# A change to a kernel

A Trainium2 kernel in raw Bass. Each change is traced through the code before it is run; then its result is given, and at the end why.

## The inputs

From the reference program:

~~~python
D_MODEL = 1024
BATCH = 1
SEQ = 2048
DEPTH = 1
HEAD_DIM = 64
A_HEADS = 8
B_HEADS = 8
B_KV_HEADS = 2
IDX_HEADS = 4
IDX_DIM = 64
TOPK_MAX = 256
WINDOW = 128
BLOCK = 128
N_BUCKETS = 32
MAX_DISTANCE = 128
D_FF = 3072
CONV_W = 3
LN_EPS = 1e-5
ALPHA = (2 * DEPTH) ** 0.25
BETA = (8 * DEPTH) ** -0.25
A_Q = A_HEADS * HEAD_DIM
A_KV = HEAD_DIM
IDX_Q = IDX_HEADS * IDX_DIM
IDX_K = IDX_DIM
IDX_W = IDX_HEADS
B_Q = B_HEADS * HEAD_DIM
B_KV = B_KV_HEADS * HEAD_DIM
GATE = 2 * D_MODEL
IN_SIZES = (A_Q, A_KV, A_KV, IDX_Q, IDX_K, IDX_W, B_Q, B_KV, B_KV, GATE)
IN_VALUE_SLOTS = (2, 8)
D_IN = sum(IN_SIZES)
SPLIT_POINTS = tuple(int(c) for c in np.cumsum(IN_SIZES)[:-1])
kernel_name = "hybrid_dsa_swa_sink_gated_deepnorm"
_drawn_inputs = setup_inputs
def setup_inputs(seed: int = 0) -> dict:
    key = jax.random.key(seed)
    ks = jax.random.split(key, 16)
    f32 = jnp.float32
    nrm = lambda k, shape, s: jax.random.normal(k, shape, f32) * s
    col_scale = jnp.concatenate([
        jnp.full((n,), BETA if idx in IN_VALUE_SLOTS else 1.0, f32)
        for idx, n in enumerate(IN_SIZES)])
    return {
        "x": nrm(ks[0], (BATCH, SEQ, D_MODEL), 1.0),
        "w_in": nrm(ks[1], (DEPTH, D_MODEL, D_IN), D_MODEL ** -0.5) * col_scale,
        "w_pa": nrm(ks[2], (DEPTH, A_Q, D_MODEL), A_Q ** -0.5 * BETA),
        "w_pb": nrm(ks[3], (DEPTH, B_Q, D_MODEL), B_Q ** -0.5 * BETA),
        "w_o": nrm(ks[4], (DEPTH, D_MODEL, D_MODEL), D_MODEL ** -0.5 * BETA),
        "attn_sinks": nrm(ks[5], (DEPTH, B_HEADS), 0.5),
        "rel_bias": nrm(ks[6], (N_BUCKETS, A_HEADS + B_HEADS), 0.5),
        "ln1_g": 1.0 + nrm(ks[7], (DEPTH, D_MODEL), 0.02),
        "ln1_b": nrm(ks[8], (DEPTH, D_MODEL), 0.02),
        "w_up": nrm(ks[9], (DEPTH, D_MODEL, 2 * D_FF), D_MODEL ** -0.5 * BETA),
        "conv_w": nrm(ks[10], (DEPTH, CONV_W, 2 * D_FF), CONV_W ** -0.5),
        "conv_b": nrm(ks[11], (DEPTH, 2 * D_FF), 0.02),
        "w_down": nrm(ks[12], (DEPTH, D_FF, D_MODEL), D_FF ** -0.5 * BETA),
        "ln2_g": 1.0 + nrm(ks[13], (DEPTH, D_MODEL), 0.02),
        "ln2_b": nrm(ks[14], (DEPTH, D_MODEL), 0.02),
    }
def setup_inputs(seed=0):
    import zlib
    import numpy as np
    out = dict(_drawn_inputs(seed))
    spreads = {}
    factors = {'w_pa': 4.281,
     'w_pb': 3.557,
     'w_o': 2.741,
     'attn_sinks': 29.528,
     'rel_bias': 7.048,
     'ln1_g': 7.754,
     'ln1_b': 8.184,
     'conv_b': 8.0,
     'ln2_g': 7.512,
     'ln2_b': 7.876}
    for name, (base, spread) in spreads.items():
        noise = np.random.default_rng([zlib.crc32(name.encode()), seed]).standard_normal(out[name].shape)
        drawn = base * np.exp(spread * noise) if base else spread * noise
        out[name] = __import__('jax').numpy.asarray(drawn.astype(out[name].dtype))
    for name, factor in factors.items():
        out[name] = (out[name] * factor).astype(out[name].dtype)
    return out
~~~

## The kernel

This version passes the check below. Parts that the changes do not touch are left out, as marked.

~~~python
from contextlib import ExitStack
import concourse.bass as bass
from concourse import mybir
ALU = mybir.AluOpType
ACT = mybir.ActivationFunctionType
AX = mybir.AxisListType
F32 = mybir.dt.float32
F32R = mybir.dt.float32r
BF16 = mybir.dt.bfloat16
I32 = mybir.dt.int32
P = 128
SEQ, DM, DH = 2048, 1024, 64
NB = SEQ // P
KT = DM // P
HEADS = 8
# ... lines 16 to 18 left out
DFF = 3072
FT = DFF // P
# ... lines 21 to 27 left out
CH = 512
NCH = SEQ // CH
BAND = 384
class Stage:
# ... lines 32 to 36 left out
    def __exit__(self, *a):
        done = self.ctx.__exit__(*a)
# ... lines 39 to 41 left out
    def sb(self, name, shape, dt):
        return self.ctx.enter_context(self.nc.sbuf_tensor(f"{self.name}_{name}", shape, dt))
    def ps(self, name, shape, dt=F32):
        return self.ctx.enter_context(self.nc.psum_tensor(f"{self.name}_{name}", shape, dt))
# ... lines 46 to 50 left out
def f32(ap):
    return ap.bitcast(F32)
# ... lines 53 to 56 left out
def stage_front(nc, xt, w_idx, w_main, rel, onehot, zt, mask, bands, ident, sca, khh, near, nearq, kva):
    with Stage(nc, "frt") as s:
# ... lines 59 to 61 left out
        M, NA = len(blocks), 5
# ... lines 63 to 69 left out
        def first(name, shape, dt):
            return early.enter_context(nc.sbuf_tensor(f"frt_{name}", shape, dt))
        xr = first("xr", [P, 2, KT, CH], F32)
# ... lines 73 to 106 left out
        S = {n: s.sem(n) for n in names}
# ... lines 108 to 123 left out
        plan = [("x", 0, 0), ("iw", 0, 0), ("x", 0, 1), ("iw", 1, 0), ("x", 1, 0), ("x", 1, 1)]
# ... lines 125 to 287 left out
        def _(act):
            counts = 0
            for op, j, k in plan:
# ... lines 291 to 322 left out
                elif op == "evict":
                    act.wait_ge(S["mm"], j + 1)
                    if j >= RO:
                        act.wait_ge(S[f"st{j % RO}"], 16 * (j // RO))
# ... lines 327 to 336 left out
        def _(dve):
# ... lines 338 to 343 left out
            def low_x(i, h):
                a, kk = i % 2, slice(4 * h, 4 * h + 4)
                dve.wait_ge(S["xhd"], 2 * i + h + 1)
                dve.tensor_tensor(xl[:, a, kk, :], xr[:, a, kk, :], f32(xh[:, a, kk, :]), ALU.subtract).then_inc(S["xld"], 1)
            def low_columns(c, t):
                dve.wait_ge(S["iev"], 3 * c + t + 1)
                if t < 2:
                    even, odd = qst[:, c % 2, 2 * t, :], qst[:, c % 2, 2 * t + 1, :]
                    dve.tensor_tensor(even[DH:P], acc[0:DH, t, :], f32(even[0:DH]), ALU.subtract)
                    dve.tensor_tensor(odd[DH:P], acc[DH:P, t, :], f32(odd[DH:P]), ALU.subtract).then_inc(S["iq"], 1)
                else:
                    cs = slice(c * CH, (c + 1) * CH)
                    dve.wait_ge(S["kz"], 1)
                    dve.tensor_tensor(klo[0:DH, cs], acc[0:DH, t, :], f32(khh[0:DH, cs]), ALU.subtract).then_inc(S["iq"], 1)
            def accumulate(g):
# ... lines 359 to 365 left out
                dve.tensor_scalar(o, rl[:, 0, 0:w], wi[:, n, 0:1], None, ALU.mult).then_inc(S["dd"], 1)
                for h in range(1, IDX_HEADS):
                    dve.wait_ge(S["rd"], IDX_HEADS * g + h + 1)
                    dve.wait_ge(S["dd"], IDX_HEADS * g + h)
                    dve.scalar_tensor_tensor(o, rl[:, h, 0:w], wi[:, n, h:h + 1], o, ALU.mult, ALU.add).then_inc(S["dd"], 1)
# ... lines 371 to 373 left out
            def begin():
# ... lines 375 to 384 left out
                dve.wait_ge(S["dv"], link(dve.tensor_scalar(neg1[:], neg[:], 1.0, None, ALU.mult)))
# ... lines 386 to 390 left out
            def turn(t):
# ... lines 392 to 402 left out
                dve.wait_ge(S["dv"], link(dve.tensor_tensor(dif[:], cnt[:], lim[:], ALU.subtract)))
                dve.wait_ge(S["dv"], link(dve.tensor_tensor(dif[:], dif[:], side[:], ALU.mult)))
# ... lines 405 to 419 left out
            def keep(i):
# ... lines 421 to 426 left out
                dve.wait_ge(S["dv"], link(dve.scalar_tensor_tensor(sel[:, 0:w], rank[:, 0:w], need[:, i:i + 1], eq[:, 0:w], ALU.is_le, ALU.mult)))
                dve.wait_ge(S["dv"], link(dve.tensor_tensor(sel[:, 0:w], sel[:, 0:w], gt[:, 0:w], ALU.add)))
                dve.tensor_scalar(src.bitcast(BF16)[:, 0:w], sel[:, 0:w], -1.0, -NEG, ALU.add, ALU.mult).then_inc(S["mkd"], 1)
# ... lines 430 to 434 left out
            for op, j, k in plan:
                if op == "x" and j < 4:
                    low_x(j, k)
                elif op == "iw":
                    kk = slice(4 * j, 4 * j + 4)
                    dve.wait_ge(S["iwh"], j + 1)
                    dve.tensor_tensor(il[:, kk, :], ir[:, kk, :], f32(ih[:, kk, :]), ALU.subtract).then_inc(S["iwl"], 1)
# ... lines 442 to 446 left out
                elif op == "wt":
                    dve.wait_ge(S["tr"], j + 1)
                    dve.tensor_scalar(wi[:, 4 * j:4 * j + 4, :], acc[:, 3, 0:4 * IDX_HEADS].rearrange("p (n h) -> p n h", n=4),
                                      IDX_HEADS ** -0.5 * DH ** -0.5, None, ALU.mult).then_inc(S["wiv"], 1)
# ... lines 451 to 524 left out
ORDER = "0 w 1 w 2 w 3 w 4 w 5 w 6 w 7 w 8 w 9 w 10 w 11 w 12 w 13 14 w 15 w w"
def stage_rest(nc, zt, mask, sinks, yt, ident, near, nearq, kva, pf, plo, phi, own, y, den, M,
               x_in, w_pa, w_pb, w_o, ln1_g, ln1_b, x1, w_up, conv_w, conv_b, w_down, ln2_g, ln2_b, out):
    with Stage(nc, "rs") as s:
        NQ, PS, LAG = 4, 4, 3
        local = iter(range(NB))
        seq = [(1, next(local)) if o == "w" else (0, int(o)) for o in ORDER.split()]
        index = {b: i for i, b in enumerate(seq)}
        pairs = [2 if kind else n + 1 for kind, n in seq]
        first = [sum(pairs[:b]) for b in range(len(seq) + 1)]
# ... lines 535 to 544 left out
        names = ("lsn", "rnd", "kr", "kdone", "tp", "tpe", "vdone", "bhd", "bl0", "bl1", "c0", "c1", "c2", "cmd", "cst",
                 "lq0", "lq1", "lm0", "lm1", "lm2", "lb0", "lb1", "qr", "qd", "kh", "kd", "vt", "vh", "vd", "sqd", "sqr", "dvl",
                 "mmd", "nm", "q2d", "std", "ex", "ph", "pl", "pv", "eva", "evd", "rc", "yd", "st0", "st1")
        S = {n: s.sem(f"a_{n}") for n in names}
        NQ, TQ, TB, R = 4, CH, 4, 3
        NU = NQ * KT
        NH, TH = 4, CH
        NS = FT
# ... lines 553 to 557 left out
        woh, wor, wol, mh, mf, ml, xr, gb1, yh, yr, yl = (M[n] for n in ("woh", "wor", "wol", "mh", "mf", "ml", "xr", "gb1", "yh", "yr", "yl"))
        ph, pr, pl, sg = ([M[f"{n}{i}"] for i in range(R)] for n in ("ph", "pr", "pl", "sg"))
        acc, ur, uh, ul = ([M[f"{n}{i}"] for i in range(2)] for n in ("acc", "ur", "uh", "ul"))
        xh, xl, hh, hl, dr, dh, dl, c = (M[n] for n in ("xh", "xl", "hh", "hl", "dr", "dh", "dl", "c"))
        gb2, cw, cb, halo = (M[n] for n in ("gb2", "cw", "cb", "halo"))
        names = ("wr", "ws", "yld0", "yld1", "yr", "ys", "pr", "ps", "sgd", "ab", "md", "mr", "mu", "mo", "rd1", "dvl", "gb1",
                 "mhd", "ms1", "pw1", "od1", "gd",
                 "tr", "xhd", "xld", "cl", "gb2", "ul0", "ul1", "uhd", "uld", "dl0", "dl1", "dhd", "dsd", "um", "cs", "cv",
                 "ge", "hm", "hr", "hs", "dm", "da", "ms2", "pw2", "od2", "so0", "so1")
        T = {n: s.sem(n) for n in names}
        wl = [s.sem(f"wl{m}") for m in range(KT)]
        pld, gl = ([s.sem(f"{n}{i}") for i in range(R)] for n in ("pld", "gl"))
# ... lines 570 to 576 stand in the diff
        for q in range(NH):
            for t in range(NS):
                ffn_plan.append(("up", q, t))
# ... lines 580 to 586 left out
        widest = index[0, NB - 1]
        last_block = len(seq) - 1
        done_by = max(index[kind, n] for kind in range(2) for n in range(TQ // P))
        def tops_of(b):
            kind, n = seq[b]
            if kind:
                return [(h, 0) for h in range(0, HEADS, 2)]
            return [(h, c) for h in range(HEADS) for c in range(-(-(n + 1) * P // CH))]
        plan, later, pend = [], [], []
        for b, (kind, n) in enumerate(seq):
            pend.append([("q", b, 0)] + ([("kv", b, 0), ("vt", b, 0)] if kind else [])
# ... lines 598 to 600 left out
        def is_ready(op, b):
            n = seq[b][1]
            if op == "q":
                return b == len(asked) and (not asked or tick > asked[b - 1])
            if op == "kv":
                return n < 2 or nv >= first[index[1, n - 2] + 1]
# ... lines 607 to 613 left out
        while nv < len(steps):
            room, left = [], 2.2
            cur = steps[nl][0] if nl < len(steps) else len(seq)
            for b in range(min(len(seq), cur + NQ)):
                while pend[b] and left > 0.3 and is_ready(pend[b][0][0], b):
                    op, _, x = pend[b].pop(0)
                    if op == "q" or op == "kv":
                        asked[b] = tick
                        plan.append((op, b, x))
# ... lines 623 to 631 left out
                    else:
                        left -= 0.2 + (0.5 if seq[b][0] else min(CH, (seq[b][1] + 1) * P - x[1] * CH) / 1024.0)
            can = nl < len(steps) and not pend[steps[nl][0]] and spread_at[steps[nl][0]] + 1 < tick
            if can:
                plan.append(("logits", *steps[nl]))
                nl += 1
            plan += room[:1]
            if nv < (nl - LAG if can else nl):
                b, i = steps[nv]
                plan.append(("values", b, (i, 0)))
                plan += room[1:2]
                plan.append(("values", b, (i, 1)))
# ... lines 644 to 657 stand in the diff
            later = later[2:]
            tick += 1
        plan += later
        users, where = [], {}
        for op, b, x in plan:
# ... lines 663 to 667 left out
        top_end = [1 + max(top_no[("top", b, x)] for x in tops_of(b)) for b in range(len(seq))]
        q_order = [b for op, b, x in plan if op == "q"]
        assert q_order == list(range(len(seq)))
        @block.sync
        def _(sp):
            def load_queries(b):
                kind, n = seq[b]
                c0 = C_QB if kind else C_QA
# ... lines 676 to 681 left out
                if not kind and n >= 2:
                    if n >= 5:
                        sp.wait_ge(S["std"], first[index[0, n - 3] + 1])
# ... lines 685 to 695 left out
            def load_unit(u):
# ... lines 697 to 703 left out
                for a in range(2):
                    r0 = C_G + a * DM + m * P
                    sp.dma_start(sg[u % R][:, a, :], zt[r0:r0 + P, q * TQ:(q + 1) * TQ]).then_inc(gl[u % R], 16)
            def load_y(q):
                if q:
                    sp.wait_ge(T["ab"], KT * q)
                for a in range(2):
                    sp.dma_start(yr[:, a], yt[a, :, q * TQ:(q + 1) * TQ].rearrange("(k p) t -> p k t", p=P)).then_inc(T[f"yld{a}"], 16)
            def load_res(v):
                sp.dma_start(xr[:, v % TB, :], x_in[v * P:(v + 1) * P, :]).then_inc(x0[v % TB], 16)
            def load_out(m):
                sp.dma_start(wor[:, :, m * P:(m + 1) * P], w_o[:, m * P:(m + 1) * P].rearrange("(k p) f -> p k f", p=P)).then_inc(wl[m], 16)
            def store_mid(q, t):
                v = TB * q + t
                sp.wait_ge(T["od1"], v + 1)
                sp.dma_start(x1[v * P:(v + 1) * P, :], xr[:, t, :]).then_inc(st[t], 16)
# ... lines 720 to 725 left out
            def load_up(k):
                sp.dma_start(ur[k % 2][:], w_up[k % NS]).then_inc(T[f"ul{k % 2}"], 16)
            def load_down(p):
# ... lines 729 to 734 stand in the diff
                    sp.wait_ge(S[f"st{i}"], 16 * sum(1 for b in range(done_by + 1) if b % 2 == i))
                load_y(0)
                load_unit(0)
                sp.wait_ge(S["std"], first[-1])
# ... lines 739 to 741 left out
            sp.dma_start(snk[:], sinks.rearrange("(o h) -> o h", o=1).broadcast_to([P, HEADS])).then_inc(S["lsn"], 16)
# ... lines 743 to 746 left out
            for op, b, x in plan:
                if op == "q" and b + 2 < len(seq):
                    load_queries(b + 2)
                elif op == "vt" and seq[b][1] + 2 < NB:
                    load_near(seq[b][1] + 2)
# ... lines 752 to 765 stand in the diff
                    if q and m == 0:
                        store_mid(q - 1, 0)
                        store_mid(q - 1, 1)
                    if u + R < NU:
# ... lines 770 to 773 left out
                    if q and 2 <= m < 2 + TB:
                        sp.wait_ge(st[m - 2], 16 * q)
                        load_res(TB * q + m - 2)
# ... lines 777 to 787 stand in the diff
            load_up(0)
            sp.wait_ge(T["md"], NU)
            for j in range(3):
                sp.dma_start(cw[:, j], conv_w[j].rearrange("(a t p) -> p a t", p=P, a=2), allow_slow_non_contiguous=True).then_inc(T["cl"], 16)
            sp.dma_start(cb[:], conv_b.rearrange("(a t p) -> p a t", p=P, a=2), allow_slow_non_contiguous=True).then_inc(T["cl"], 16)
            load_up(1)
            store_mid(NQ - 1, 0)
            store_mid(NQ - 1, 1)
            sp.wait_ge(T["uld"], 1)
            load_up(2)
            sp.wait_ge(T["mo"], NB)
# ... lines 799 to 802 left out
            store_mid(NQ - 1, 2)
            store_mid(NQ - 1, 3)
            for t in range(TB):
                sp.wait_ge(st[t], 16 * NQ)
            for i, v in enumerate((ln2_g, ln2_b)):
                sp.dma_start(gb2[:, i, :], v.broadcast_to([P, DM])).then_inc(T["gb2"], 16)
# ... lines 809 to 834 left out
        def _(pool):
# ... lines 836 to 848 left out
            pool.tensor_tensor(blo[:, 0], near[:, 0], f32(bhi[:, 0]), ALU.subtract).then_inc(S["bl0"], 1)
# ... lines 850 to 860 left out
            pool.memset(cms[:, 0:1], 0.0).then_inc(S["c2"], 1)
            pool.wait_ge(S["c2"], 10)
            pool.memset(f32(klb[DH:P, 0:5]), 0.0).then_inc(S["c2"], 1)
# ... lines 864 to 884 stand in the diff
                pool.tensor_tensor(rstd2[:, t:t + 1], mv2[:, t, 1:2], mhalf[:], ALU.pow).then_inc(T["pw2"], 1)
        @block.scalar
        def _(act):
            def round_near(kind):
                if kind:
                    act.wait_ge(S["rnd"], 3)
                act.activation(bhi[:, kind], near[:, kind], ACT.Copy).then_inc(S["bhd"], 1)
            for half in range(2):
                act.activation(khh[half * DH:(half + 1) * DH], kva[0:DH], ACT.Copy).then_inc(S["kr"], 1)
            def queries(b):
                act.wait_ge(S[f"lq{b % 2}"], 32 * (b // 2 + 1))
                if b >= NQ:
                    act.wait_ge(S["std"], first[b - NQ + 1])
                act.activation(qst[:, b % NQ, :], kr[:, b % 2, :], ACT.Copy, scale=SCALE).then_inc(S["qr"], 1)
                act.activation(q2[:, b % NQ, :], kr[:, b % 2, :], ACT.Copy, scale=SCALE).then_inc(S["qr"], 1)
            def window_keys(n):
                act.wait_ge(S[f"lb{n % 2}"], 96 * (n // 2 + 1))
                if n >= 2:
                    act.wait_ge(S["std"], first[index[1, n - 2] + 1])
                act.activation(khb[:, n % 2], kbr[:, n % 2, 0], ACT.Copy)
                act.activation(khb[:, 2 + n % 3], kbr[:, n % 2, 1], ACT.Copy).then_inc(S["kh"], 1)
            def window_values(n):
                act.wait_ge(S["vt"], n + 1)
                if n >= 2:
                    act.wait_ge(S["pv"], first[index[1, n - 2] + 1])
# ... lines 910 to 912 left out
            def exponential(k):
# ... lines 914 to 919 left out
                if k >= PS:
                    act.wait_ge(S["pv"], k - PS + 1)
# ... lines 922 to 924 left out
            def evict(b):
                act.wait_ge(S["pv"], first[b + 1])
                if b >= 2:
                    act.wait_ge(S[f"st{b % 2}"], 16 * (b // 2))
# ... lines 929 to 933 left out
                last.then_inc(S["eva"], 1)
# ... lines 935 to 939 left out
            def weights(u):
                act.wait_ge(pld[u % R], 32 * (u // R + 1))
                act.activation(ph[u % R][:], pr[u % R][:], ACT.Copy).then_inc(T["pr"], 1)
                act.wait_ge(gl[u % R], 32 * (u // R + 1))
                act.activation(sg[u % R][:], sg[u % R][:], ACT.Sigmoid).then_inc(T["sgd"], 1)
            def inputs(q):
                if q:
                    act.wait_ge(T["ab"], KT * q)
                else:
                    act.wait_ge(S["pv"], first[widest + 1])
                for a in range(2):
                    act.wait_ge(T[f"yld{a}"], 16 * (q + 1))
                    act.activation(yh[:, a], yr[:, a], ACT.Copy).then_inc(T["yr"], 1)
            for op, b, x in plan:
# ... lines 954 to 960 left out
                elif op == "kv":
                    window_keys(seq[b][1])
                elif op == "vt":
                    window_values(seq[b][1])
# ... lines 965 to 978 stand in the diff
                    for o in out_at[m] if q == 0 else ():
                        act.wait_ge(wl[o], 16)
                        act.activation(woh[:, :, o * P:(o + 1) * P], wor[:, :, o * P:(o + 1) * P], ACT.Copy).then_inc(T["wr"], 1)
# ... lines 982 to 985 left out
                if q + 1 < NQ:
                    inputs(q + 1)
            def round_up(k):
                act.wait_ge(T[f"ul{k % 2}"], 16 * (k // 2 + 1))
# ... lines 990 to 995 stand in the diff
            def round_x(q, g):
                b, half = g // 2, g % 2
# ... lines 998 to 1000 left out
            def centre(k, a):
# ... lines 1002 to 1004 left out
                act.activation(c[:, k % 2, a, :], up(k, a), ACT.Identity, scale=cw[:, 2, a, k % NS:k % NS + 1],
                               bias=cb[:, a, k % NS:k % NS + 1]).then_inc(T["cs"], 1)
            def gate(k):
# ... lines 1008 to 1012 left out
                act.activation(hh[:, k % RH, :], c[:, k % 2, 0, :], ACT.Copy).then_inc(T["hr"], 1)
# ... lines 1014 to 1016 left out
            act.wait_ge(T["mo"], NB)
# ... lines 1018 to 1034 left out
        def _(dve):
# ... lines 1036 to 1041 left out
            def low_values():
                for t in range(4):
                    dve.wait_ge(S["tpe"], t + 1)
                    src = banks[:, t * CH:(t + 1) * CH].rearrange("p (n c) -> p n c", n=4)
                    dve.tensor_tensor(vlo[:, 4 * t:4 * t + 4, 0:DH], src[:, :, DH:P], f32(vhi[:, 4 * t:4 * t + 4, 0:DH]),
                                      ALU.subtract).then_inc(S["vdone"], 1)
            dve.tensor_copy(bq[:, 0], nearq[:, 0]).then_inc(S["rnd"], 1)
            dve.tensor_copy(idb[:], ident[:]).then_inc(S["cst"], 1)
            dve.tensor_scalar(own[0:HEADS].rearrange("p (h q) -> p h q", h=HEADS),
                              ident[0:HEADS, 0:HEADS].rearrange("p (h o) -> p h o", o=1).broadcast_to([HEADS, HEADS, P]),
                              -1.0, None, ALU.mult).then_inc(S["cst"], 1)
            dve.tensor_copy(bq[:, 1], nearq[:, 1]).then_inc(S["rnd"], 1)
            dve.wait_ge(S["cst"], 2)
            def prepare():
                dve.wait_ge(S["lsn"], 16)
                dve.tensor_copy(near[0:1, 1, 1, :].rearrange("p (h q) -> p h q", h=HEADS),
                                snk[0:1].rearrange("p (h o) -> p h o", o=1).broadcast_to([1, HEADS, P])).then_inc(S["rnd"], 1)
                dve.wait_ge(S["kr"], 1)
                dve.tensor_tensor(klo[0:DH], kva[0:DH], f32(khh[0:DH]), ALU.subtract).then_inc(S["kdone"], 1)
                low_values()
                dve.tensor_copy(idr[:], ident[:]).then_inc(S["cst"], 1)
                dve.tensor_copy(irep[:].rearrange("p (a b) -> p a b", a=4),
                                ident[:].rearrange("p (a b) -> p a b", a=1).broadcast_to([P, 4, P])).then_inc(S["cst"], 1)
                dve.wait_ge(S["bhd"], 2)
                dve.tensor_tensor(blo[:, 1], near[:, 1], f32(bhi[:, 1]), ALU.subtract).then_inc(S["bl1"], 1)
            def top(b, x):
                kind, n = seq[b]
# ... lines 1069 to 1088 left out
            def negmax(b):
                kind, n = seq[b]
                dve.wait_ge(S["sqr"], top_end[b])
                if kind:
# ... lines 1093 to 1095 left out
            def spread(b):
                dve.wait_ge(S["nm"], b + 1)
                src = sq[0:HEADS, where[("spread", b, 0)] % 2, 0:P]
                dve.tensor_tensor(q2[DH:DH + HEADS, b % NQ, :].rearrange("p (h q) -> p h q", h=HEADS),
                                  src.rearrange("p (o q) -> p o q", o=1).broadcast_to([HEADS, HEADS, P]),
                                  own[0:HEADS].rearrange("p (h q) -> p h q", h=HEADS), ALU.mult).then_inc(S["q2d"], 1)
            def evict(b):
                dve.wait_ge(S["pv"], first[b + 1])
                if b >= 2:
                    dve.wait_ge(S[f"st{b % 2}"], 16 * (b // 2))
                oe = ov[:, CH:QW].rearrange("p (a e q) -> p a e q", a=2, e=2)
                for e in range(2):
                    rows = slice(e * DH, (e + 1) * DH)
# ... lines 1109 to 1114 stand in the diff
                ties += 1
                ins.then_inc(T["dvl"], 1)
                dve.wait_ge(T["dvl"], ties)
# ... lines 1118 to 1127 stand in the diff
                dve.wait_ge(T["sgd"], u + 1)
                b = 4 * (q % 2) + 2 * (u % 2)
                for a in range(2):
                    dve.tensor_tensor(sg[u % R][:, a, :], ps[:, b + a, :], sg[u % R][:, a, :], ALU.mult).then_inc(T["gd"], 1)
# ... lines 1132 to 1135 left out
            def low_mix(u):
                m = u % KT
                dve.wait_ge(T["mr"], u + 1)
                dve.tensor_tensor(ml[:, m, :], mf[:, m, :], f32(mh[:, m, :]), ALU.subtract).then_inc(T["mu"], 1)
            def spread_of(o, stat, mv, b, done):
# ... lines 1141 to 1144 left out
                dve.tensor_scalar(mv[:, b, 1:2], mv[:, b, 1:2], EPS, None, ALU.add).then_inc(T[done], 1)
            def moments1(q, t):
                v, o = TB * q + t, xr[:, t, :]
# ... lines 1148 to 1150 left out
                dve.scalar_tensor_tensor(o, o, ALPHA, ps[:, b:b + 2, :].rearrange("p a b -> p (a b)"), ALU.mult, ALU.add).then_inc(T["rd1"], 1)
                dve.wait_ge(T["rd1"], v + 1)
                spread_of(o, stat1, mv1, t, "ms1")
            def norm1(q, t):
                v, o = TB * q + t, xr[:, t, :]
                dve.wait_ge(T["pw1"], v + 1)
                tie(dve.scalar_tensor_tensor(o, o, mv1[:, t, 0:1], gb1[:, 0, :], ALU.subtract, ALU.mult))
                dve.scalar_tensor_tensor(o, o, rstd1[:, t:t + 1], gb1[:, 1, :], ALU.mult, ALU.add).then_inc(T["od1"], 1)
            def low_up(k):
# ... lines 1160 to 1162 left out
                dve.tensor_tensor(ul[k % 2][:], ur[k % 2][:], f32(uh[k % 2][:]), ALU.subtract).then_inc(T["uld"], 1)
            def low_down(p):
                dve.wait_ge(T["dhd"], p + 1)
                dve.tensor_tensor(dl[:, p % 2], dr[:, p % 2], f32(dh[:, p % 2]), ALU.subtract).then_inc(T["dsd"], 1)
            def low_x(q, g):
# ... lines 1168 to 1170 left out
                dve.tensor_tensor(xl[:, dst, b * P:(b + 1) * P], ps[:, g % 4, :].rearrange("p (j f) -> p j f", j=4),
                                  f32(xh[:, dst, b * P:(b + 1) * P]), ALU.subtract).then_inc(T["xld"], 1)
            def conv(k, a):
# ... lines 1174 to 1184 left out
                dve.scalar_tensor_tensor(o[:, 2:TH], src[:, 0:TH - 2], w0, o[:, 2:TH], ALU.mult, ALU.add).then_inc(T["cv"], 1)
            def value(k):
# ... lines 1187 to 1189 left out
                dve.tensor_tensor(g, g, c[:, k % 2, 1, :], ALU.mult).then_inc(T["hm"], 1)
                dve.wait_ge(T["hr"], k + 1)
                dve.tensor_tensor(hl[:, k % RH, :], g, f32(hh[:, k % RH, :]), ALU.subtract).then_inc(T["hs"], 1)
            def add_down(q, g, ch, blocks):
                p = 2 * (q * NG + g) + ch
                for b in blocks:
                    o = acc[q % 2][:, b, ch * CH:(ch + 1) * CH]
                    dve.wait_ge(T["dm"], TB * p + b + 1)
                    if g == 0:
                        dve.scalar_tensor_tensor(o, o, ALPHA, ps[:, 4 + b, :], ALU.mult, ALU.add).then_inc(T["da"], 1)
# ... lines 1200 to 1204 left out
            def norm2(q, b):
# ... lines 1206 to 1208 left out
                dve.scalar_tensor_tensor(o, o, rstd2[:, b:b + 1], gb2[:, 1, :], ALU.mult, ALU.add).then_inc(T["od2"], 1)
# ... lines 1210 to 1216 left out
            for op, b, x in plan:
                kind, n = seq[b]
                if op == "q":
                    dve.wait_ge(S["qr"], 2 * (b + 1))
                    dve.scalar_tensor_tensor(qst[DH:P, b % NQ, :], kr[DH:P, b % 2, :], SCALE, f32(qst[DH:P, b % NQ, :]),
                                             ALU.mult, ALU.subtract).then_inc(S["qd"], 1)
                elif op == "kv":
                    dve.wait_ge(S["kh"], n + 1)
                    dve.tensor_tensor(klb[0:DH, n % 2], kbr[0:DH, n % 2, 0], f32(khb[0:DH, n % 2]), ALU.subtract)
                    dve.tensor_tensor(klb[0:DH, 2 + n % 3], kbr[0:DH, n % 2, 1], f32(khb[0:DH, 2 + n % 3]), ALU.subtract).then_inc(S["kd"], 1)
                elif op == "vt":
                    src = sq[:, where[(op, b, x)] % 2, 0:2 * P].rearrange("p (v g d) -> p v g d", v=2, g=2)
                    dve.wait_ge(S["vh"], n + 1)
                    dve.tensor_tensor(vlb[:, n % 2, :, 0:DH], src[:, 0], f32(vhb[:, n % 2, :, 0:DH]), ALU.subtract)
                    dve.tensor_tensor(vlb[:, 2 + n % 3, :, 0:DH], src[:, 1], f32(vhb[:, 2 + n % 3, :, 0:DH]), ALU.subtract).then_inc(S["vd"], 1)
# ... lines 1232 to 1234 left out
                    negmax(b)
                    if b == 0:
                        prepare()
# ... lines 1238 to 1255 stand in the diff
                    u = KT * q + m
                    if (m > 1 or (m == 1 and q == 0)) and u + 1 < NU:
                        weights(u + 1)
                    for o in out_at[m] if q == 0 else ():
                        dve.wait_ge(T["wr"], o + 1)
                        dve.tensor_tensor(wol[:, :, o * P:(o + 1) * P], wor[:, :, o * P:(o + 1) * P], f32(woh[:, :, o * P:(o + 1) * P]),
# ... lines 1262 to 1272 stand in the diff
                norm1(q, 1)
                if q + 1 < NQ:
                    weights(KT * (q + 1) + 1)
# ... lines 1276 to 1281 left out
                if q + 1 < NQ:
                    weights(KT * (q + 1) + 2)
# ... lines 1284 to 1292 left out
            for op, q, x in ffn_plan:
                if op == "turn":
                    low_x(q, x)
                elif op == "up":
# ... lines 1297 to 1306 left out
                    if q and x < TB:
                        if q == 1 and x == 0:
                            dve.wait_ge(T["gb2"], 32)
# ... lines 1310 to 1314 left out
            for b in range(TB):
# ... lines 1316 to 1319 left out
                dve.scalar_tensor_tensor(o, o, rstd2[:, b:b + 1], gb2[:, 1, :], ALU.mult, ALU.add).then_inc(T["od2"], 1)
        @block.tensor
        def _(pe):
# ... lines 1323 to 1330 left out
            def bank(u):
                r = where[u]
                if r >= 2:
# ... lines 1334 to 1338 left out
                    else:
                        pe.wait_ge(S["vd"], seq[b][1] + 1)
                return r % 2
            def top(b, x):
                kind, n = seq[b]
# ... lines 1344 to 1366 left out
            def operands(b, i):
                kind, n = seq[b]
# ... lines 1369 to 1373 left out
            def logits(b, i):
                kind, n = seq[b]
# ... lines 1376 to 1411 left out
            def values(b, i, g):
                k = first[b] + i
                kind, n = seq[b]
# ... lines 1415 to 1421 left out
                if i == 0 and b:
                    if g == 0:
                        pe.wait_ge(S["eva"], b)
                    else:
                        pe.wait_ge(S["evd"], b)
# ... lines 1427 to 1432 left out
                if g:
                    last.then_inc(S["pv"], 1)
# ... lines 1435 to 1465 left out
            def products(u):
# ... lines 1467 to 1473 left out
                for a in range(2):
                    pe.wait_ge(T["ys"], 2 * q + a + 1)
# ... lines 1476 to 1505 left out
            def fall(q, g, ch, blocks):
# ... lines 1507 to 1510 left out
                if p == 0:
                    pe.wait_ge(T["rd1"], NB)
# ... lines 1513 to 1551 left out
            pe.wait_ge(S["ex"], first[-1])
            for q in range(NQ):
                for m in range(KT):
                    products(KT * q + m)
                if q == 0:
                    pe.wait_ge(S["eva"], len(seq))
                    pe.wait_ge(S["evd"], len(seq))
# ... lines 1559 to 1583 left out
def build(nc, x, xt, w_idx, w_main, w_pa, w_pb, w_o, attn_sinks, rel_bias, ln1_g, ln1_b, w_up, conv_w, conv_b, w_down, ln2_g, ln2_b,
# ... lines 1585 to 1588 left out
    yt = nc.dram_tensor("yt", (2, HEADS * DH, SEQ), F32).ap()
    x1 = nc.dram_tensor("x1", (SEQ, DM), F32).ap()
    turns = ExitStack()
    def alias(*specs):
        held = [turns.enter_context(nc.sbuf_tensor(name, shape, dt)) for name, shape, dt in specs]
        turns.close()
        return held
    with nc.sbuf_tensor("ident", [P, P], F32) as ident:
# ... lines 1597 to 1604 left out
        def place(name, kb, shape, dt):
            if kb:
                turns.enter_context(nc.sbuf_tensor(f"before_{name}", [P, int(256 * kb)], F32))
            M[name] = turns.enter_context(nc.sbuf_tensor(f"m_{name}", shape, dt))
            turns.close()
        M = {}
        for name, kb, shape, dt in [
# ... lines 1612 to 1615 left out
                ("bq", 147.5, [P, 2, HEADS, 2 * P], BF16), ("cm", 155.5, [P, 2 * P], BF16), ("cms", 156, [P, P], BF16),
                ("idb", 156.25, [P, P], BF16), ("idr", 156.5, [P, P], F32R), ("irep", 157.5, [P, CH], BF16),
                ("junk", 159, [P, 2, CH], BF16), ("mx", 161, [P, 2, HEADS, NCH], F32),
# ... lines 1619 to 1627 stand in the diff
                ("sg0", 201.75, [P, 2, CH], F32), ("sg1", 152, [P, 2, CH], F32), ("sg2", 156, [P, 2, CH], F32),
                ("stat1", 160, [P, 4, 2, 6], F32), ("stat2", 160.25, [P, 4, 2, 6], F32), ("mv1", 160.5, [P, 4, 2], F32),
                ("mv2", 160.75, [P, 4, 2], F32), ("rstd1", 161, [P, 4], F32), ("rstd2", 161.25, [P, 4], F32), ("mhalf", 161.5, [P, 1], F32),
                ("yr", 161.75, [P, 2, 4, CH], F32), ("yl", 161.75, [P, 2, 4, CH], F32R), ("yh", 177.75, [P, 2, 4, CH], F32R),
# ... lines 1632 to 1640 stand in the diff
        sca, = alias(("sca", [P, area], F32))
        near, nearq = alias(("near", [P, 2, 2, QW], F32), ("nearq", [P, 2, HEADS, 2 * P], F32))
        pf, = alias(("pf", [P, 4, QW], F32))
        plo, phi, own = alias(("plo", [P, 4, QW], F32R), ("phi", [P, 4, QW], F32R), ("own", [P, QW], F32))
        with nc.sbuf_tensor("area", [P, area], F32):
            khh, = alias(("khh", [P, SEQ], F32R))
            kva, = alias(("kva", [P, SEQ], F32))
            y, den = alias(("y", [P, 2, 4, P], F32), ("den", [P, 2, 4, P], F32))
            with nc.sbuf_tensor("strip", [P, SEQ], F32):
                stage_front(nc, xt, w_idx, w_main, rel_bias, onehot, zt, mask, bands, ident, sca, khh, near, nearq, kva)
                stage_rest(nc, zt, mask, attn_sinks[0], yt, ident, near, nearq, kva, pf, plo, phi, own, y, den, M,
                           x[0], w_pa[0], w_pb[0], w_o[0], ln1_g, ln1_b, x1, w_up[0], conv_w[0], conv_b[0], w_down[0], ln2_g, ln2_b, out[0])
# ... lines 1653 to 1700 left out
~~~

## The check

Each version is built for the chip and then run in the instruction-level simulator with its race detector on. The run must end, and the outputs must be finite and agree with the reference within bounds. A version can fail by a data race, a semaphore race, a deadlock, NaN or inf, wrong values, a read of memory that it has not written, or a refusal by the build. The simulator fills memory that was never written with NaN and refuses most reads of bytes that still belong to an earlier tile.

## Change 1, to the kernel above

~~~diff
--- before.py
+++ after.py
@@ -570,7 +570,8 @@
         x0, st = ([s.sem(f"{n}{i}") for i in range(TB)] for n in ("x0", "st"))
         ax = [[s.sem(f"ax{i}{b}") for b in range(TB)] for i in range(2)]
         NF = TB * (NP - 2)
-        out_at = [(), (), (0,), (1,), (2,), (3,), (4, 5), (6, 7)]
+        out_at = [(), (), (0,), (1, 2), (3,), (4, 5), (6,), (7,)]
+        invert_at = {0: (0, 1), 1: (2, 3), KT + 2: (4,), KT + 3: (5,), KT + 4: (6,), KT + 5: (7,)}
         def up(k, a):
             return ps[:, 2 * (k % 2) + a, :]
         ffn_plan = []
@@ -644,14 +645,15 @@
                 plan += room[2:]
                 nv += 1
                 if i == pairs[b] - 1:
+                    done = [("invert", b, a) for a in range(4)] + [("scale", b, 0)]
+                    if b == len(seq) - 1:
+                        plan += held
                     plan.append(("finish", b, 0))
-                    done = [("invert", b, a) for a in range(4)] + [("scale", b, 0)]
-                    if b == len(seq) - 2:
-                        held = done
-                    elif b == len(seq) - 1:
-                        later += held + done
-                    else:
+                    if b < len(seq) - 3:
                         later += done
+                    elif b == len(seq) - 3:
+                        later += done[:2]
+                        held = done[2:]
             else:
                 plan += room[1:]
             plan += later[:2]
@@ -729,6 +731,10 @@
                 g, ch = p // 2 % NG, p % 2
                 sp.dma_start(dr[:, ch], w_down[g * G * P:(g + 1) * G * P, ch * CH:(ch + 1) * CH]
                              .rearrange("(i p) d -> p i d", p=P)).then_inc(T[f"dl{ch}"], 16)
+            def store_y(b):
+                kind, n = seq[b]
+                sp.wait_ge(S["yd"], b + 1)
+                sp.dma_start(yt[kind, :, n * P:(n + 1) * P].rearrange("(a p) q -> p a q", p=P), y[:, b % 2]).then_inc(S[f"st{b % 2}"], 16)
             def begin_tail():
                 sp.wait_ge(S["std"], first[widest + 1])
                 for i in (0, 1):
@@ -752,14 +758,9 @@
                 elif op == "values" and b == widest and x == (NB - 1, 1):
                     begin_tail()
                 elif op == "scale":
-                    kind, n = seq[b]
-                    sp.wait_ge(S["yd"], b + 1)
-                    sp.dma_start(yt[kind, :, n * P:(n + 1) * P].rearrange("(a p) q -> p a q", p=P), y[:, b % 2]).then_inc(S[f"st{b % 2}"], 16)
-            sp.wait_ge(S["st0"], 16 * NB)
-            sp.wait_ge(S["st1"], 16 * NB)
+                    store_y(b)
+            sp.wait_ge(S["pv"], first[-1])
             load_out(0)
-            for m in range(1, 4):
-                load_out(m)
             for q in range(NQ):
                 for m in range(KT):
                     u = KT * q + m
@@ -777,11 +778,19 @@
                         if q == 2:
                             load_rows(0, m - 2)
                     if q == 0:
-                        if m < 4:
-                            load_out(m + 4)
-                            load_res(m)
-                        elif m < 6:
-                            sp.dma_start(gb1[:, m - 4, :], (ln1_g, ln1_b)[m - 4].broadcast_to([P, DM])).then_inc(T["gb1"], 16)
+                        for o in ((1,), (2, 3), (4,), (5,), (6,), (7,))[m] if m < 6 else ():
+                            load_out(o)
+                        if m == 2:
+                            store_y(last_block - 1)
+                        if m >= 4:
+                            load_res(m - 4)
+                    elif q == 1 and m < 2:
+                        sp.dma_start(gb1[:, m, :], (ln1_g, ln1_b)[m].broadcast_to([P, DM])).then_inc(T["gb1"], 16)
+                    elif q == 1 and m == 6:
+                        store_y(last_block)
+                if q + 2 == NQ:
+                    for i in (0, 1):
+                        sp.wait_ge(S[f"st{i}"], 16 * NB)
                 if q + 1 < NQ:
                     load_y(q + 1)
             sp.wait_ge(T["ab"], NU)
@@ -864,21 +873,26 @@
             pool.wait_ge(S["c2"], 11)
             pool.memset(f32(klb[DH:DH + HEADS]), 1.0).then_inc(S["c2"], 1)
             pool.wait_ge(S["c2"], 12)
+            def scale(b):
+                pool.wait_ge(S["eva"], b + 1)
+                pool.wait_ge(S["evd"], b + 1)
+                pool.wait_ge(S["rc"], 4 * (b + 1))
+                pool.tensor_tensor(y[:, b % 2], y[:, b % 2], den[:, b % 2], ALU.mult).then_inc(S["yd"], 1)
             for op, b, x in plan:
                 if op == "logits":
                     k = first[b] + x
                     pool.wait_ge(S["ph"], k + 1)
                     pool.tensor_tensor(plo[:, k % PS, :], pf[:, k % PS, :], f32(phi[:, k % PS, :]), ALU.subtract).then_inc(S["pl"], 1)
                 elif op == "scale":
-                    pool.wait_ge(S["eva"], b + 1)
-                    pool.wait_ge(S["evd"], b + 1)
-                    pool.wait_ge(S["rc"], 4 * (b + 1))
-                    pool.tensor_tensor(y[:, b % 2], y[:, b % 2], den[:, b % 2], ALU.mult).then_inc(S["yd"], 1)
+                    scale(b)
+            scale(last_block - 1)
             pool.wait_ge(T["mhd"], 1)
             for v in range(NB):
                 t = v % TB
                 pool.wait_ge(T["ms1"], v + 1)
                 pool.tensor_tensor(rstd1[:, t:t + 1], mv1[:, t, 1:2], mhalf[:], ALU.pow).then_inc(T["pw1"], 1)
+                if v == TB - 1:
+                    scale(last_block)
             for v in range(NB):
                 t = v % TB
                 pool.wait_ge(T["ms2"], v + 1)
@@ -965,14 +979,17 @@
                 elif op == "logits":
                     exponential(first[b] + x)
                 elif op == "finish":
+                    if b == last_block:
+                        weights(1)
                     evict(b)
-                    if b == last_block - 1:
+                    if b == last_block - 2:
                         inputs(0)
+                    elif b == last_block - 1:
                         weights(0)
             for q in range(NQ):
                 for m in range(KT):
                     u = KT * q + m
-                    if u + 1 < NU and (m != 1 or q == 0):
+                    if u and u + 1 < NU and (m != 1 or q == 0):
                         weights(u + 1)
                     if q and m == 0:
                         weights(u + 2)
@@ -990,6 +1007,9 @@
                 act.activation(uh[k % 2][:], ur[k % 2][:], ACT.Copy).then_inc(T["uhd"], 1)
             def round_down(p):
                 act.wait_ge(T[f"dl{p % 2}"], 16 * (p // 2 + 1))
+                if p == 0:
+                    for t in range(TB):
+                        act.wait_ge(st[t], 16 * NQ)
                 if p >= 2:
                     act.wait_ge(T["dm"], TB * (p - 1))
                 act.activation(dh[:, p % 2], dr[:, p % 2], ACT.Copy).then_inc(T["dhd"], 1)
@@ -1109,6 +1129,12 @@
                     dve.tensor_copy(den[rows, b % 2, 2:4], oe[DH:P, :, e, :])
                     last = dve.tensor_copy(y[rows, b % 2, 2:4], oe[0:DH, :, e, :])
                 last.then_inc(S["evd"], 1)
+            def invert(b, x):
+                if x < 2:
+                    dve.wait_ge(S["eva"], b + 1)
+                else:
+                    dve.wait_ge(S["evd"], b + 1)
+                dve.reciprocal(den[:, b % 2, x], den[:, b % 2, x]).then_inc(S["rc"], 1)
             ties = 0
             def tie(ins):
                 nonlocal ties
@@ -1118,10 +1144,9 @@
             def weights(u):
                 dve.wait_ge(T["pr"], u + 1)
                 dve.tensor_tensor(pl[u % R][:], pr[u % R][:], f32(ph[u % R][:]), ALU.subtract).then_inc(T["ps"], 1)
-            def inputs(q):
-                for a in range(2):
-                    dve.wait_ge(T["yr"], 2 * q + a + 1)
-                    dve.tensor_tensor(yl[:, a], yr[:, a], f32(yh[:, a]), ALU.subtract).then_inc(T["ys"], 1)
+            def low_rows(q, a):
+                dve.wait_ge(T["yr"], 2 * q + a + 1)
+                dve.tensor_tensor(yl[:, a], yr[:, a], f32(yh[:, a]), ALU.subtract).then_inc(T["ys"], 1)
             def gates(u):
                 q, m = u // KT, u % KT
                 dve.wait_ge(T["ab"], u + 1)
@@ -1238,18 +1263,16 @@
                 elif op == "spread":
                     spread(b)
                 elif op == "finish":
+                    if b == last_block - 1:
+                        low_rows(0, 0)
+                    elif b == last_block:
+                        weights(1)
                     evict(b)
                     if b == last_block - 1:
-                        inputs(0)
+                        low_rows(0, 1)
                         weights(0)
-                    elif b == last_block:
-                        weights(1)
                 elif op == "invert":
-                    if x < 2:
-                        dve.wait_ge(S["eva"], b + 1)
-                    else:
-                        dve.wait_ge(S["evd"], b + 1)
-                    dve.reciprocal(den[:, b % 2, x], den[:, b % 2, x]).then_inc(S["rc"], 1)
+                    invert(b, x)
             dve.memset(mhalf[:], -0.5).then_inc(T["mhd"], 1)
             for q in range(NQ):
                 for m in range(KT):
@@ -1262,11 +1285,14 @@
                                           ALU.subtract).then_inc(T["ws"], 1)
                     if q == 0 or m > 1:
                         gates(u)
+                        for x in invert_at.get(u, ()):
+                            invert(last_block - 1 + x // 4, x % 4)
                         low_mix(u)
                 if q == 0:
                     dve.wait_ge(T["gb1"], 32)
                 if q + 1 < NQ:
-                    inputs(q + 1)
+                    low_rows(q + 1, 0)
+                    low_rows(q + 1, 1)
                 moments1(q, 0)
                 moments1(q, 1)
                 norm1(q, 0)
@@ -1619,9 +1645,9 @@
                 ("mm8", 161.25, [P, 2, HEADS], F32), ("snk", 161.5, [P, HEADS], F32),
                 ("khh", 161.75, [P, SEQ], F32R), ("klo", 169.75, [P, SEQ], F32R), ("vhi", 177.75, [P, NB, P], F32R),
                 ("vlo", 185.75, [P, NB, P], F32R), ("msk", 193.75, [P, 3, SEQ], BF16),
-                ("woh", 0, [P, KT, DM], F32R), ("wor", 32, [P, KT, DM], F32), ("wol", 32, [P, KT, DM], F32R),
+                ("woh", 0, [P, KT, DM], F32R), ("wor", 96, [P, KT, DM], F32), ("wol", 96, [P, KT, DM], F32R),
                 ("mh", 64, [P, KT, CH], F32R), ("mf", 80, [P, KT, CH], F32), ("ml", 80, [P, KT, CH], F32R),
-                ("xr", 96, [P, 4, DM], F32), ("gb1", 112, [P, 2, DM], F32), ("acc0", 120, [P, 4, DM], F32),
+                ("xr", 48, [P, 4, DM], F32), ("gb1", 128, [P, 2, DM], F32), ("acc0", 32, [P, 4, DM], F32),
                 ("ph0", 193.75, [P, 2, 4, P], F32R), ("ph1", 136, [P, 2, 4, P], F32R), ("ph2", 140, [P, 2, 4, P], F32R),
                 ("pr0", 197.75, [P, 2, 4, P], F32), ("pr1", 144, [P, 2, 4, P], F32), ("pr2", 148, [P, 2, 4, P], F32),
                 ("pl0", 197.75, [P, 2, 4, P], F32R), ("pl1", 144, [P, 2, 4, P], F32R), ("pl2", 148, [P, 2, 4, P], F32R),
@@ -1632,9 +1658,9 @@
                 ("xh", 161.75, [P, KT, CH], F32R), ("xl", 177.75, [P, KT, CH], F32R), ("acc1", 84, [P, 4, DM], F32),
                 ("ur0", 136, [P, 2, KT, P], F32), ("uh0", 144, [P, 2, KT, P], F32R), ("ul0", 152, [P, 2, KT, P], F32R),
                 ("ur1", 193.75, [P, 2, KT, P], F32), ("uh1", 0, [P, 2, KT, P], F32R), ("ul1", 8, [P, 2, KT, P], F32R),
-                ("hh", 16, [P, 6, CH], F32R), ("hl", 28, [P, 6, CH], F32R), ("dr", 40, [P, 2, 3, CH], F32),
-                ("dh", 52, [P, 2, 3, CH], F32R), ("dl", 64, [P, 2, 3, CH], F32R), ("c", 76, [P, 2, 2, CH], F32),
-                ("gb2", 100, [P, 2, DM], F32), ("cw", 201.75, [P, 3, 2, FT], F32), ("cb", 202.75, [P, 2, FT], F32),
+                ("hh", 16, [P, 6, CH], F32R), ("hl", 100, [P, 6, CH], F32R), ("dr", 112, [P, 2, 3, CH], F32),
+                ("dh", 48, [P, 2, 3, CH], F32R), ("dl", 64, [P, 2, 3, CH], F32R), ("c", 76, [P, 2, 2, CH], F32),
+                ("gb2", 128, [P, 2, DM], F32), ("cw", 201.75, [P, 3, 2, FT], F32), ("cb", 202.75, [P, 2, FT], F32),
                 ("halo", 203.75, [P, 2, 2, FT, 2], F32)]:
             place(name, kb, shape, dt)
         area = 9600
~~~

### Trace

1. Hunks in the diff's order.
 - `out_at` is respread; new `invert_at` maps u = 0, 1, 10..13 to reciprocals of the last two blocks.
 - Plan: `done` of block len-3 is split, `held` is placed before the last "finish", and the last two blocks have no invert/scale in the plan.
 - SP: new `store_y(b)` (`yd`, `st0/st1`, `y`, `yt`). The wait for all y stores before `load_out(0)` becomes `sp.wait_ge(S["pv"], first[-1])`.
 - SP unit loop: `load_out` is respread, `store_y(30)` is at q=0 m=2, `load_res` is at q=0 m>=4, the `gb1` loads move to q=1 m<2, `store_y(31)` is at q=1 m=6, and the `st0/st1` waits follow q=2.
 - Pool: `scale` becomes a helper, called for block 30 before `mhd` and for block 31 after v=3.
 - ACT: `weights(1)` and `inputs(0)` move; `round_down(0)` waits for `st[t]`.
 - DVE: `invert` helper, `low_rows` in place of `inputs`, inverts in the unit loop.
 - Placement: `wor/wol` 32→96, `xr` 96→48, `gb1` 112→128, `acc0` 120→32, `hl` 100, `dr` 112, `dh` 48, `gb2` 128.

2. Plan. ORDER has 32 entries, so `last_block` = 31. "finish" 29 queues two inverts and holds invert 2, 3 and scale 29; `plan += held` puts those before "finish" 31. Blocks 30 and 31 get 4 inverts each from `invert_at`: `1 + x // 4` over x = 0..7 covers 30 then 31. `rc` reaches 124 after u=1 and 128 after u=13, matching `4 * (b + 1)`. Every u in `invert_at` satisfies `q == 0 or m > 1` (u=10 is q=1, m=2). The counts close.

3. Can `store_y(30)` at q=0 m=2 block SP for ever? It waits for `yd` >= 31, thus Pool `scale(30)`, thus `rc` 124, thus DVE inverts after `gates(0)` and `gates(1)`. DVE needs `T["ab"]` 1 and 2 from PE, with weights(0), (1) already rounded and subtracted. At m=2, DVE wants `wr` 1, and `load_out(0)` went out before the loop. No part of that depends on SP beyond m=2, so this pair moves on.

4. Moved `load_out`. m=0 loads 1, m=1 loads 2, 3, then 4, 5, 6, 7 at m=2..5. ACT and DVE use o=0 at m=2, (1, 2) at m=3, 3 at m=4, (4, 5) at m=5, 6 at m=6, 7 at m=7. Each was issued at a strictly smaller m, so order is kept. DVE and ACT are not starved here.

5. Moved `gb1` loads: who needs them, and when? The only printed consumer wait is in the DVE unit loop, after the m loop of q=0:
 `if q == 0: dve.wait_ge(T["gb1"], 32)`. It precedes `low_rows(1, 0)`, `moments1(0, 0)`, `moments1(0, 1)` and the first `norm1`. Two DMAs of 16 each make 32, so both loads must be issued before DVE can go past q=0.
 Before the change they were issued at q=0, m=4 and 5. Now they sit in `elif q == 1 and m < 2`, at u=8 and u=9.

6. What does SP wait for before reaching the first of them? At the end of q=0, `load_y(1)` waits for `ab` >= 8. PE products 0..7 and their operands come from weights and rows prepared before DVE's `gb1` wait, so nothing in the printed part stops it there.
 Then q=1, m=0, u=8. Directly after `u = KT * q + m` comes
 `if q and m == 0: store_mid(q - 1, 0); store_mid(q - 1, 1)`.
 With q=1 that is `store_mid(0, 0)`: v = 0, `sp.wait_ge(T["od1"], 1)`; then v = 1, `od1` >= 2. The `gb1` DMA stands further down the same iteration, so SP's stream cannot reach it until `od1` is 2. SP's second `gb1` DMA is one trip later still.

7. Who increments `od1`? Only `norm1` in the printed code: `dve.scalar_tensor_tensor(o, o, rstd1[:, t:t + 1], gb1[:, 1, :], ALU.mult, ALU.add).then_inc(T["od1"], 1)`. It reads `gb1`, so the DVE wait is needed. The first `norm1(0, 0)` stands after `dve.wait_ge(T["gb1"], 32)` on the same stream. DVE waits for `gb1` = 32 while it is 0; SP waits for `od1` = 1 while it is 0. Each engine runs its own instruction stream (the Trainium skill's overview), so neither can skip ahead. Could another queue issue `gb1`? The removed lines were the two DMAs that gave exactly 32, and the changed lines are their only replacement. The cycle is complete.

8. Is the end of q=0 reached without an earlier fault? SP at q=0 m=4..7 issues `load_res(0..3)` into `xr` at 48 to 64 KiB. What else lived there during attention is in left-out lines (1612 to 1615), so nothing can be concluded about that overlap, nor about `wor` at 96 to 128.

9. `acc0` at 32 to 48 KiB. The `area` tensor is 9600 × 4 = 38400 bytes, 37.5 KiB, so `y` is at 37.5 to 41.5 and `den` at 41.5 to 45.5, both inside `acc0`. `store_y(31)` at q=1 m=6 reads y slot 1 (39.5 to 41.5). `load_rows(0, m - 2)` at q=2, m=2..5 appears to fill `acc0` (its body is left out), and the `st0/st1` waits come only after that m loop. The Trainium skill's DMA page says the completion semaphore is the ordering an author has, so this looks like a second fault, a write over a store's source. It lies at u=18 and later, beyond the point where SP stops.

10. Others, briefly. Pool `scale(31)` after v=3 needs `ms1` 4, which DVE also cannot give past the `gb1` wait. ACT's `round_down(0)` waits for `st[t]` 64, which guards `dh` over `xr`; it is never reached.

11. Weighing. The cycle SP `od1` → DVE `norm1` → DVE `gb1` wait → SP `gb1` load holds on every schedule and comes at u=8. The `acc0` overlap comes later and depends on an unseen body. The forecast is a deadlock, with SP stuck in `store_mid(0, 0)` and DVE stuck on `T["gb1"]`.

Verdict before the run: it deadlocks (chance of passing: 3 in 100).

### Result

The version deadlocked.

~~~text
DeadlockException: Deadlock detected!
simulate(): machine quiescent with 9 timeline(s) still parked — deadlock:
  Core 0: DVE waits for SP, SP waits for DVE.
  Core 0: DVE is stuck at I-14252 (EventSemaphore, just before kernel.py:1149): rs_gb1 (Sem164) is 0 and must be >= 32. SP I-7848 (DMACopy, kernel.py:788) would add 16, but comes 8 instructions after I-7835, where SP is stuck; 1 more instruction would add to it.
  Core 0: SP is stuck at I-7835 (DMACopy, kernel.py:721): rs_od1 (Sem168) is 0 and must be >= 1. DVE I-14279 (TensorScalarPtr, kernel.py:1183) would add 1, but comes 16 instructions after I-14252, where DVE is stuck; 15 more instructions would add to it.
  Core 0: ACT is stuck at I-10351 (EventSemaphore, just before kernel.py:1002): rs_md (Sem158) is 8 and must be >= 9. DVE I-14314 (TensorTensor, kernel.py:1160) would add 1, but comes 37 instructions after I-14252, where DVE is stuck; 23 more instructions would add to it.
  Core 0: PE is stuck at I-23316 (EventSemaphore, just before kernel.py:54): rs_rd1 (Sem162) is 0 and must be >= 2. DVE I-14258 (TensorScalarPtr, kernel.py:1176) would add 1, but comes 4 instructions after I-14252, where DVE is stuck; 15 more instructions would add to it.
  Core 0: PL is stuck at I-8905 (TensorTensor, kernel.py:893): rs_ms1 (Sem166) is 0 and must be >= 1. DVE I-14265 (TensorScalarPtr, kernel.py:1170) wo
~~~

## Why change 1 failed

Another version passed the same check. Against the failing version:

~~~diff
--- before.py
+++ after.py
@@ -784,8 +784,8 @@
                             store_y(last_block - 1)
                         if m >= 4:
                             load_res(m - 4)
-                    elif q == 1 and m < 2:
-                        sp.dma_start(gb1[:, m, :], (ln1_g, ln1_b)[m].broadcast_to([P, DM])).then_inc(T["gb1"], 16)
+                        if m >= 6:
+                            sp.dma_start(gb1[:, m - 6, :], (ln1_g, ln1_b)[m - 6].broadcast_to([P, DM])).then_inc(T["gb1"], 16)
                     elif q == 1 and m == 6:
                         store_y(last_block)
                 if q + 2 == NQ:
~~~

`norm1` reads `gb1`, so DVE holds `if q == 0: dve.wait_ge(T["gb1"], 32)` before the first `moments1` and `norm1`. The change moved the only two `gb1` DMAs (16 each, together 32) into `elif q == 1 and m < 2:`. In the trip q=1, m=0, SP first runs `store_mid(q - 1, 0)`, whose `sp.wait_ge(T["od1"], v + 1)` asks for 1. Only `norm1` increments `od1`, and it stands behind DVE's wait.

SP therefore parks with `od1` at 0, and DVE parks with `gb1` at 0. The message reports this pair: SP at I-7835 with the adding DMA, I-7848, 8 instructions later; DVE at I-14252 with its increment 16 instructions later. ACT, PE and PL all wait on semaphores that the message traces to DVE (`md`, `rd1`) or that only DVE's moments raise (`ms1`).

The repair issues the loads inside `if q == 0` at m=6 and 7, as `gb1[:, m - 6, :]`. Both precede the first `store_mid`, so the cycle itself is gone and nothing is merely hidden from the check.

The deciding rule comes from the code's program order together with the Trainium skill's overview: each engine has its own instruction stream and synchronizes only through semaphores. A chip would hang as well (not run).

The trace in hindsight. The forecast was right. Steps 5 to 7 decided it: two loads of 16 against a wait for 32, placed behind `store_mid(0, 0)`, which needs `od1` at 1. The message names the same two waits and values. Step 9's suspicion of a second fault was not borne out in the check.

Step 8 stopped at left-out lines for `xr` and `wor`. Step 9 rested on the unseen body of `load_rows`. Its byte ranges recount: y slot 1 at 39.5 to 41.5 KiB lies inside `acc0` at 32 to 48. The repair leaves those lines alone, so the passing version has the same layout, and its run reported no race there. That settles the doubt for the check; the chip's behaviour is not run.

To carry over. When a load is moved later on an issuing queue, list the waits that now stand before it on that queue and check whether any needs an increment from an instruction that itself waits for that load.
